# A change to a kernel

A Trainium2 kernel in Tile for eight cores. Each change is traced through the code before it is run; then its result is given, and at the end why.

## The inputs

From the reference program:

~~~python
D_MODEL = 1024
BATCH = 1
SEQ = 256
DEPTH = 2
MOBA_HEADS = 8
MOBA_HEAD_DIM = 64
MOBA_WIDTH = MOBA_HEADS * MOBA_HEAD_DIM
MOBA_BLOCK = 256
MOBA_TOPK = 3
ROPE_THETA = 10000.0
RET_HEADS = 4
RET_QK_DIM = 128
RET_V_DIM = 256
RET_QK_WIDTH = RET_HEADS * RET_QK_DIM
RET_V_WIDTH = RET_HEADS * RET_V_DIM
RET_CHUNK = 256
PEER_N_KEYS = 128
PEER_N_EXPERTS = PEER_N_KEYS * PEER_N_KEYS
PEER_HEADS = 8
PEER_KEY_DIM = 256
PEER_TOPK = 16
PEER_TOKEN_CHUNK = 128
DN_ALPHA = (2.0 * DEPTH) ** 0.25
DN_BETA = (8.0 * DEPTH) ** -0.25
LN_EPS = 1e-5
NEG = -1e30
IN_SIZES = (MOBA_WIDTH, MOBA_WIDTH, MOBA_WIDTH, RET_QK_WIDTH, RET_QK_WIDTH, RET_V_WIDTH, RET_V_WIDTH, D_MODEL, D_MODEL)
IN_WIDTH = sum(IN_SIZES)
SPLIT_POINTS = tuple(int(v) for v in np.cumsum(IN_SIZES)[:-1])
kernel_name = 'hybrid_moba_retnet_peer_deepnorm'
_drawn_inputs = setup_float32
def setup_float32(seed: int = 0) -> dict:
    key = jax.random.key(0)
    ks = jax.random.split(key, 14)
    f32 = jnp.float32
    offsets = np.concatenate([[0], np.cumsum(IN_SIZES)])
    col_scale = np.ones((IN_WIDTH,), np.float32)
    col_scale[offsets[2]:offsets[3]] = DN_BETA
    col_scale[offsets[5]:offsets[6]] = DN_BETA
    x = jax.random.normal(ks[0], (BATCH, SEQ, D_MODEL), f32)
    w_in = jax.random.normal(ks[1], (DEPTH, D_MODEL, IN_WIDTH), f32) * (D_MODEL ** -0.5) * jnp.asarray(col_scale)
    w_moba_out = jax.random.normal(ks[2], (DEPTH, MOBA_WIDTH, D_MODEL), f32) * (MOBA_WIDTH ** -0.5) * DN_BETA
    w_ret_out = jax.random.normal(ks[3], (DEPTH, RET_V_WIDTH, D_MODEL), f32) * (RET_V_WIDTH ** -0.5) * DN_BETA
    w_out = jax.random.normal(ks[4], (DEPTH, D_MODEL, D_MODEL), f32) * (D_MODEL ** -0.5) * DN_BETA
    ln1_g = 1.0 + 0.02 * jax.random.normal(ks[5], (DEPTH, D_MODEL), f32)
    ln1_b = 0.02 * jax.random.normal(ks[6], (DEPTH, D_MODEL), f32)
    peer_w_query = jax.random.normal(ks[7], (DEPTH, D_MODEL, PEER_HEADS * PEER_KEY_DIM), f32) * (D_MODEL ** -0.5)
    peer_sub_keys = jax.random.normal(ks[8], (DEPTH, 2, PEER_N_KEYS, PEER_KEY_DIM // 2), f32) * ((PEER_KEY_DIM // 2) ** -0.5)
    peer_u = jax.random.normal(ks[9], (DEPTH, PEER_N_EXPERTS, D_MODEL), f32) * (D_MODEL ** -0.5)
    peer_v = jax.random.normal(ks[10], (DEPTH, PEER_N_EXPERTS, D_MODEL), f32) * DN_BETA
    ln2_g = 1.0 + 0.02 * jax.random.normal(ks[11], (DEPTH, D_MODEL), f32)
    ln2_b = 0.02 * jax.random.normal(ks[12], (DEPTH, D_MODEL), f32)
    return {'x': x, 'w_in': w_in, 'w_moba_out': w_moba_out, 'w_ret_out': w_ret_out, 'w_out': w_out,
            'ln1_g': ln1_g, 'ln1_b': ln1_b, 'peer_w_query': peer_w_query, 'peer_sub_keys': peer_sub_keys,
            'peer_u': peer_u, 'peer_v': peer_v, 'ln2_g': ln2_g, 'ln2_b': ln2_b}
def setup_float32(seed=0):
    import zlib
    import numpy as np
    out = dict(_drawn_inputs(seed))
    spreads = {}
    factors = {}
    for name, (base, spread) in spreads.items():
        noise = np.random.default_rng([zlib.crc32(name.encode()), seed]).standard_normal(out[name].shape)
        drawn = base * np.exp(spread * noise) if base else spread * noise
        out[name] = __import__('jax').numpy.asarray(drawn.astype(out[name].dtype))
    for name, factor in factors.items():
        out[name] = (out[name] * factor).astype(out[name].dtype)
    return out
def setup_inputs():
    return {k: jnp.asarray(v).astype(jnp.bfloat16) for k, v in setup_float32(0).items()}
~~~

## The kernel

This version passes the check below. Parts that the changes do not touch are left out, as marked.

~~~python
import math
import numpy as np
import ml_dtypes
import concourse.bass as bass
from concourse import mybir
from concourse.kernels.custom_comms import mesh
BF = mybir.dt.bfloat16
F32 = mybir.dt.float32
U16 = mybir.dt.uint16
A = mybir.AluOpType
F = mybir.ActivationFunctionType
X = mybir.AxisListType.X
GROUPS = [list(range(8))]
DEPTH = 2
ALPHA = (2.0 * DEPTH) ** 0.25
# ... lines 16 to 26 left out
def _tables():
# ... lines 28 to 36 left out
    decay = np.where(diff >= 0, np.exp(log_g[:, None, None] * np.maximum(diff, 0.0)), 0.0) * 128 ** -0.5
    mask = np.where(pos[None, :] <= pos[:, None], 0.0, NEG).reshape(2, 128, 256).transpose(1, 0, 2).reshape(128, 512)
    sel = np.zeros((8, 128, 16), np.float32)
    for r in range(8):
        for q in range(16):
            sel[r, r * 16 + q, q] = 1.0
    b = ml_dtypes.bfloat16
    code = [a * 16 + c for a0, a1, n in CANDS for a in range(a0, a1) for c in range(n)]
    ints = np.concatenate([np.arange(128), np.arange(128), np.array(code)]).astype(np.int32)
    small = np.concatenate([np.eye(128), mask, sel.sum(0), np.full((128, 128), 1.0 / 1024.0)], axis=1).astype(b)
    return dict(rope=tab, decay=decay.reshape(4, 2, 128, 256).transpose(0, 2, 1, 3).reshape(4, 128, 512).astype(np.float32),
                sel=sel.astype(b), small=small, ints=np.tile(ints[None], (128, 1)))
def kernel(tc, ins, outs):
    nc = tc.nc
    pid = nc.sync.partition_id()
    pv = nc.vector.partition_id()
    tabs = {k: nc.inline_tensor(v, name="tab_" + k) for k, v in _tables().items()}
    from contextlib import ExitStack
    ET = mybir.EngineType
    with ExitStack() as es:
        cp = es.enter_context(tc.sbuf_pool(name="const", bufs=1))
        wp = es.enter_context(tc.sbuf_pool(name="wts", bufs=1))
        up = es.enter_context(tc.sbuf_pool(name="ustage", bufs=6))
        sp = es.enter_context(tc.sbuf_pool(name="work", bufs=1))
# ... lines 61 to 63 left out
        def mm():
            return pm.tile([128, 512], F32, name="mm")
        def ut():
            return pu.tile([128, 1024], BF, name="ut")
        small = cp.tile([128, 784], BF, name="small")
        ident, mask, selq, onesb = small[:, 0:128], small[:, 128:640], small[:, 640:656], small[:, 656:784]
# ... lines 70 to 79 stand in the diff
                    after(dma, old)
                    break
            recent.append((dma, cost))
            return dma
        xin = [sp.tile([128, 1024], BF, name=f"xin{t}", tag=("P0", "P1")[t]) for t in range(2)]
        for t in range(2):
            nc.sync.dma_start(out=xin[t][:], in_=ins["x"][0].rearrange("(r h i) d -> h r i d", h=2, i=16)[t])
        W = [dict() for _ in range(DEPTH)]
        def load_mixer(l, load):
            w = W[l]
            wi = ins["w_in"][l]
            def cols(c0, n):
                return wi[:, bass.ds(c0, n)].rearrange("(c p) n -> p c n", p=128)
# ... lines 93 to 107 stand in the diff
            load(nc.sync.dma_start(out=g[:, :, 0:128], in_=cols(4608 + pid * 128, 128)), 1.4)
            load(nc.sync.dma_start(out=g[:, :, 128:256], in_=cols(5632 + pid * 128, 128)), 1.4)
        def load_outs(l, load):
            w = W[l]
            ro = wp.tile([128, 8, 128], BF, name="wRO")
            w["RO"] = ro
            load(nc.sync.dma_start(out=ro[:], in_=ins["w_ret_out"][l][:, bass.ds(pid * 128, 128)].rearrange("(c p) n -> p c n", p=128)), 1.4)
            mo = wp.tile([128, 8, 128], BF, name="wMO")
            w["MO"] = mo
            for k in range(2):
                load(nc.sync.dma_start(out=mo[k * 64:(k + 1) * 64], in_=ins["w_moba_out"][l][:, bass.ds(pid * 128, 128)].rearrange("(c p) n -> p c n", p=64)))
            wo = wp.tile([128, 1024], BF, name="wO")
            w["O"] = wo
            load(nc.sync.dma_start(out=wo[:], in_=ins["w_out"][l][bass.ds(pid * 128, 128), :]))
        def load_q(l, gate=None):
            w = W[l]
            wq = wp.tile([128, 8, 256], BF, name="wQ")
            w["Q"] = wq
            for k in range(2):
                paced(nc.sync.dma_start(out=wq[:, 4 * k:4 * k + 4], in_=ins["peer_w_query"][l][k * 512:(k + 1) * 512, bass.ds(pid * 256, 256)].rearrange("(c p) n -> p c n", p=128)), gate=gate if k == 0 else None)
            sk = wp.tile([128, 2, 128], BF, name="wK")
            w["K"] = sk
            paced(nc.sync.dma_start(out=sk[:], in_=ins["peer_sub_keys"][l].rearrange("k p d -> p k d")))
        def load_u(l, k0, k1, gate=None):
            us = W[l].setdefault("U", [])
            for k in range(k0, k1):
                u = up.tile([128, 1024], BF, name="wU")
                us.append(u)
                paced(nc.sync.dma_start(out=u[:], in_=ins["peer_u"][l][k * 128:(k + 1) * 128]), gate=gate if k == k0 else None)
        def load_v(l, k0, k1, gate=None):
            if k0 == 0:
                W[l]["V"] = wp.tile([128, 16, 1024], BF, name="wV")
            for k in range(k0, k1):
                paced(nc.sync.dma_start(out=W[l]["V"][:, k], in_=ins["peer_v"][l][k * 128:(k + 1) * 128]), gate=gate if k == k0 else None)
        def free_load(dma, cost=0):
# ... lines 143 to 163 stand in the diff
        nc.gpsimd.iota(iota16[:], [[1, 16], [0, 16]], base=0, channel_multiplier=0, allow_small_or_imprecise_dtypes=True)
        ones = cp.tile([128, 128], F32, name="ones")
        nc.vector.memset(ones[:], 1.0 / 1024.0)
        scrap = cp.tile([128, 2], F32, name="scrap")
        mhalf = cp.tile([128, 2], F32, name="mhalf")
        nc.vector.memset(mhalf[:], -0.5)
        nc.vector.memset(scrap[:, bass.ds(pv % 2, 1)], 0.0)
        def warm(n, rhs):
            ps = mm()
            for _ in range(n):
                nc.tensor.matmul(ps[:, 0:rhs.shape[-1]], ident, rhs, start=True, stop=True)
        xc = sp.tile([128, 8, 256], BF, name="xc", tag="ohi")
        for t in range(2):
            ps = ut()
            for c in range(8):
# ... lines 179 to 185 stand in the diff
            ps = ut()
            for c in range(8):
                nc.tensor.transpose(ps[:, c * 32:(c + 1) * 32], xown[:, c * 128:(c + 1) * 128], ident[:32, :32])
            nc.vector.tensor_copy(xs0[:].rearrange("p h c i -> p c h i"), ps[:, 0:256].rearrange("p (c h i) -> p c h i", c=8, h=2))
            ps = ut()
            nc.tensor.transpose(ps[:, 0:64], lnrow[:], ident[:64, :64])
            nc.vector.tensor_copy(ln[:], ps[:, 0:64])
            gains = ln[:].rearrange("p (n g) -> p n g", n=2)[:, :, 0:16]
            nc.vector.tensor_scalar(out=gains, in0=gains, scalar1=C2, scalar2=None, op0=A.mult)
        def lnpar(which, l):
            o = which * 16 + l * 8
            return ln[:, o:o + 8]
        def transpose_keys(l):
            ps = ut()
            for k in range(2):
                nc.tensor.transpose(ps[:, k * 128:(k + 1) * 128], W[l]["K"][:, k], ident)
            kt = wp.tile([128, 2, 128], BF, name="wKT")
            W[l]["KT"] = kt
            nc.scalar.copy(kt[:].rearrange("p k e -> p (k e)"), ps[:, 0:256])
        todo = []
        def fill(n, engines="a"):
            for k in range(n):
                if not todo:
                    return
                l, i = todo.pop(0)
                if i == 0:
                    W[l]["UT"] = wp.tile([128, 8, 16, 128], BF, name="wUT")
                ps = ut()
                for c in range(8):
                    nc.tensor.transpose(ps[:, c * 128:(c + 1) * 128], W[l]["U"][i][:, c * 128:(c + 1) * 128], ident)
                src = ps[:].rearrange("p (c e) -> p c e", c=8)
                (nc.vector.tensor_copy if engines[k % len(engines)] == "v" else nc.scalar.copy)(W[l]["UT"][:, :, i], src)
# ... lines 218 to 221 left out
        def mixer(l, xt, xall, xs):
# ... lines 223 to 225 left out
            t12s = [sp.tile([128, 2, 384], BF, name=f"t12_{t}", tag=f"P{t}") for t in range(2)]
            th = sp.tile([128, 2, 128], F32, name="th", tag="tky0")
            qkT = sp.tile([128, 2, 256], BF, name="qkT")
            mqk = sp.tile([64, 2, 256], BF, name="mqk")
# ... lines 230 to 268 stand in the diff
                nc.scalar.activation(th[:, t], bps[t][:, 320:448], F.Tanh, scale=0.5)
                nc.vector.scalar_tensor_tensor(out=sg[:, t], in0=th[:, t], scalar=1.0, in1=bps[t][:, 320:448], op0=A.add, op1=A.mult)
            mS, mp, mz, mdg, mpt, mpT = ([None] * 2 for _ in range(6))
            def scores(t):
                mS[t] = S = mm()
                nc.tensor.matmul(S[:, 0:256], mqk[:, 0, t * 128:(t + 1) * 128], mqk[:, 1, :], start=True, stop=False)
                nc.tensor.matmul(S[:, 0:256], ident, mask[:, t * 256:(t + 1) * 256], start=False, stop=True)
            def expo(t):
                n = 256
                nm = sp.tile([128, 1], F32, name=f"nm{t}")
                nc.vector.tensor_reduce(out=nm[:], in_=mS[t][:, 0:n], axis=X, op=A.max, negate=True)
                mp[t] = sp.tile([128, 256], BF, name=f"p{t}")
                mz[t] = sp.tile([128, 1], F32, name=f"z{t}")
                nc.scalar.activation(mp[t][:, 0:n], mS[t][:, 0:n], F.Exp, bias=nm[:], accum_out=mz[t][:])
            def diag(t):
                rz = sp.tile([128, 1], F32, name=f"rz{t}")
                nc.vector.reciprocal(rz[:], mz[t][:])
                mdg[t] = sp.tile([128, 128], BF, name=f"dg{t}")
                nc.vector.tensor_scalar(out=mdg[t][:], in0=ident, scalar1=rz[:], scalar2=None, op0=A.mult)
            def probs(t):
                mpt[t] = pt = mm()
                for k in range(2):
                    nc.tensor.matmul(pt[:, k * 128:(k + 1) * 128], mp[t][:, k * 128:(k + 1) * 128], mdg[t][:], start=True, stop=True)
                mpT[t] = sp.tile([128, 256], BF, name=f"pT{t}")
                nc.scalar.copy(mpT[t][:], pt[:, 0:256])
# ... lines 294 to 297 left out
            def ret_scores():
                sps = mm()
                for m in range(2):
                    nc.tensor.matmul(sps[:, m * 256:(m + 1) * 256], qkT[:, 1, m * 128:(m + 1) * 128], qkT[:, 0, :], start=True, stop=True)
                return sps
            def ret_decay(sps):
                sv = sps[:].rearrange("p (m c) -> p m c", m=2)
                for t in range(2):
                    cs = slice(t * 128, (t + 1) * 128)
                    nc.vector.tensor_tensor(out=sT[:, :, cs], in0=sv[:, :, cs], in1=decay[:, :, cs], op=A.mult)
            mv = sp.tile([128, 2, 2], F32, name="mv")
            yps = [None] * 2
            def ret_y(t):
                yps[t] = yp = mm()
                for m in range(2):
                    nc.tensor.matmul(yp[:, 0:256], sT[:, m, t * 128:(t + 1) * 128], vv[:, m, 0:256], start=(m == 0), stop=(m == 1))
            def ret_stats(t):
                st = sp.tile([128, 6], F32, name=f"st{t}")
                nc.vector.bn_stats(st[:], yps[t][:, 0:256])
                nc.vector.bn_aggr(mv[:, t], st[:])
            rs = sp.tile([128, 2], F32, name="rs")
            def ret_rs():
                ve = sp.tile([128, 2], F32, name="ve")
                nc.vector.tensor_scalar(out=ve[:], in0=mv[:, :, 1], scalar1=EPS, scalar2=None, op0=A.add)
                nc.gpsimd.tensor_tensor(out=rs[:], in0=ve[:], in1=mhalf[:], op=A.pow)
            def ret_norm():
                yr0s = []
                for t in range(2):
                    yr0 = sp.tile([128, 128], F32, name=f"yr0{t}")
                    yr0s.append(yr0)
                    nc.vector.scalar_tensor_tensor(out=yr0[:], in0=yps[t][:, bass.ds((pv % 2) * 128, 128)], scalar=mv[:, t, 0:1], in1=sg[:, t], op0=A.subtract, op1=A.mult)
                psT = ut()
                for t in range(2):
# ... lines 331 to 337 stand in the diff
                    gp[0] = mm()
                last = None
                for c in range(8):
# ... lines 341 to 436 stand in the diff
                for n in range(2):
                    op = mm()
# ... lines 439 to 451 stand in the diff
            def bi_(a):
                return a.unsqueeze(2).to_broadcast([128, H, 8, 16])
            def bc_(a):
                return a.unsqueeze(1).unsqueeze(3).to_broadcast([128, H, 8, 16])
# ... lines 456 to 467 stand in the diff
            e2 = sps[:, 32:32 + n].rearrange("p (h i) -> p h i", h=H)
            nc.tensor.matmul(sps[:, 0:n], ones[:], part[:].rearrange("p h i -> p (h i)"), start=True, stop=True)
            for c in range(8):
                nc.tensor.matmul(sps[:, 32:32 + n], onesb, sq[:, :, c, :], start=(c == 0), stop=(c == 7))
# ... lines 472 to 476 left out
            nc.vector.tensor_tensor(out=y[:], in0=a[:], in1=a[:], op=A.mult)
            nc.vector.scalar_tensor_tensor(out=v[:], in0=e2, scalar=EPS, in1=y[:], op0=A.add, op1=A.subtract)
            nc.vector.tensor_tensor(out=d[:], in0=z, in1=bi_(a[:]), op=A.subtract)
            nc.vector.tensor_scalar(out=y[:].bitcast(I32), in0=v[:].bitcast(I32), scalar1=-0.5, scalar2=float(0x5f3759df), op0=A.mult, op1=A.add)
            nc.vector.tensor_tensor(out=a[:], in0=y[:], in1=y[:], op=A.mult)
            nc.vector.tensor_tensor(out=a[:], in0=a[:], in1=v[:], op=A.mult)
            nc.vector.tensor_tensor(out=d[:], in0=d[:], in1=bc_(lnpar(gi, l)), op=A.mult)
            nc.vector.scalar_tensor_tensor(out=a[:], in0=a[:], scalar=K1, in1=a[:], op0=A.add, op1=A.mult)
            nc.vector.scalar_tensor_tensor(out=y[:], in0=a[:], scalar=K0, in1=y[:], op0=A.add, op1=A.mult)
            nc.vector.tensor_tensor(out=d[:], in0=d[:], in1=bi_(y[:]), op=A.mult)
# ... lines 487 to 494 stand in the diff
            v = sp.tile([128, 2, 16], F32, name=f"tv{p}")
            nc.vector.scalar_tensor_tensor(out=ky[:].bitcast(I32), in0=Ss[p][:, 0:256].bitcast(I32), scalar=-128, in1=ints[:, 0:256], op0=A.bitwise_and, op1=A.bitwise_or)
            yield
# ... lines 498 to 503 left out
            yield
            cd = sp.tile([128, NC], F32, name=f"tcd{p}")
            o = 0
            for a0, a1, n in CANDS:
                m = (a1 - a0) * n
                nc.vector.tensor_tensor(out=cd[:, o:o + m].rearrange("p (a b) -> p a b", b=n), in0=v[:, 0, a0:a1].unsqueeze(2).to_broadcast([128, a1 - a0, n]),
                                        in1=v[:, 1, 0:n].unsqueeze(1).to_broadcast([128, a1 - a0, n]), op=A.add)
                o += m
            nc.vector.scalar_tensor_tensor(out=cd[:].bitcast(I32), in0=cd[:].bitcast(I32), scalar=-256, in1=ints[:, 256:256 + NC], op0=A.bitwise_and, op1=A.bitwise_or)
            yield
# ... lines 514 to 520 left out
            yield
# ... lines 522 to 540 left out
            pay = sp.tile([128, 16, 3], BF, name=f"tpay{p}")
# ... lines 542 to 559 left out
        def peer(l, zt, finish, following=None):
            w = W[l]
            zt, fetch = zt
            x = sp.tile([128, 2, 8, 16], F32, name="xs")
# ... lines 564 to 576 left out
            xa = sp.tile([128, 2, 8, 16], F32, name="xa")
# ... lines 578 to 583 left out
            def query(p, k, src, first):
                for c in range(8):
                    ins_ = nc.tensor.matmul(qps[p][k][:, 0:128], w["Q"][:, c, k * 128:(k + 1) * 128], src[:, :, p, c, :],
                                            start=(first and c == 0), stop=(not first and c == 7))
                return ins_
            def split_hi(p, k):
                nc.scalar.copy(qh[:, k, p], qps[p][k][:, 0:128])
            def split_lo(p, k):
                nc.vector.tensor_tensor(out=ql[:, k, p], in0=qps[p][k][:, 0:128], in1=qh[:, k, p], op=A.subtract)
            def search(p):
                S = mm()
                for k in range(2):
                    for i, src in enumerate((qh, ql)):
                        nc.tensor.matmul(S[:, k * 128:(k + 1) * 128], src[:, k, p], w["KT"][:, k], start=(i == 0), stop=(i == 1))
# ... lines 598 to 604 left out
            def hidden(i):
                if i % 2 == 0:
                    hps[0] = mm()
# ... lines 608 to 611 left out
                if i % 2 == 1:
                    pend.append((i, hp))
            query(0, 0, xh, True)
# ... lines 615 to 621 stand in the diff
                split_lo(0, k)
            query(1, 1, xh, True)
            query(1, 0, xl, False)
# ... lines 625 to 628 left out
            def steps(g, n):
                for _ in range(n):
                    if next(g, 0) == 0:
# ... lines 632 to 636 left out
            steps(tops[0], 2)
            for k in range(2):
                split_lo(1, k)
# ... lines 640 to 646 stand in the diff
                steps(tops[0], 5 if i == 2 else 99)
                hidden(i)
                if i >= 5:
# ... lines 650 to 652 left out
            def spread(p):
                ai = pays[p]
                kp = mm()
                for s in range(3):
                    nc.tensor.matmul(kp[:, s * 16:(s + 1) * 16], ai[:, :, :, s].rearrange("p h k -> p (h k)"), sel[:], start=True, stop=True)
# ... lines 658 to 664 stand in the diff
                yield
                for b in range(4):
                    def bq(s):
                        return ijg[:, s, 4 * b:4 * b + 4].unsqueeze(1).to_broadcast([128, 128, 4])
                    nc.vector.tensor_tensor(out=ohi[:, b], in0=iotaj[:], in1=bq(0), op=A.is_equal)
                    nc.vector.tensor_tensor(out=ohj[:, b], in0=iotaj[:], in1=bq(1), op=A.is_equal)
                    nc.vector.tensor_tensor(out=ohi[:, b], in0=ohi[:, b], in1=bq(2), op=A.mult)
                    wpz = mm()
                    for q in range(4):
                        nc.tensor.matmul(wpz[:, q * 128:(q + 1) * 128], ohj[:, b, :, q], ohi[:, b, :, q], start=True, stop=True)
                    nc.scalar.copy(ws[:, :, 4 * b:4 * b + 4].rearrange("p i q -> p q i"), wpz[:].rearrange("p (q i) -> p q i", q=4))
                    if b == 3:
# ... lines 677 to 679 left out
                        if p == 0 and l + 1 < DEPTH:
                            load_u(l + 1, 0, 6)
                    yield
            spreads = [spread(0), spread(1)]
            next(spreads[0])
# ... lines 685 to 696 stand in the diff
            gv = G[:].rearrange("p i (r h q) -> p i r h q", r=8, h=2)
            xo = sp.tile([128, 2, 8, 16], F32, name="xo")
            hio = sp.tile([128, 2, 16, 8], BF, name="hio")
# ... lines 700 to 702 left out
            def gated(p):
                P = sp.tile([128, 16, 128], BF, name=f"P{p}")
                Ps.append(P)
                for i4 in range(4):
                    sl = slice(i4 * 4, i4 * 4 + 4)
                    gated_ops.append(nc.vector.tensor_tensor(out=P[:, sl].rearrange("p i (r q) -> p i r q", r=8), in0=gv[:, sl, :, p, :],
                                            in1=wrs[p][:, :, sl, :].rearrange("p r i q -> p i r q"), op=A.mult))
            def reduce_(p):
                rc = rc2[:, p]
                fp = mm()
                for c in range(8):
                    first = nc.tensor.matmul(fp[:, c * 16:c * 16 + 16], rc[:, c * 128:(c + 1) * 128], selq, start=True, stop=True)
                zp = sp.tile([128, 1, 8, 16], F32, name=f"zp{p}")
                nc.vector.tensor_tensor(out=zp[:, 0].rearrange("p c i -> p (c i)"), in0=fp[:, 0:128], in1=xa[:, p].rearrange("p c i -> p (c i)"), op=A.add)
                norm = layernorm(zp[:], 1, 2, 3, l, xo[:, p:p + 1], hio[:, p:p + 1].rearrange("p h i c -> p h c i"), f"b{p}", lambda: finish(p, hio))
                next(norm)
                yield first
                yield from norm
            ob2 = sp.tile([128, 2, 1024], BF, name="ob")
            spots = ((0, 4), (0, 9), (0, 12), (0, 15), (1, 2))
            gated(0)
            if l + 1 < DEPTH:
                gates = [gated_ops[0]]
# ... lines 726 to 732 stand in the diff
                if p == 1:
                    gated(1)
                    if l + 1 < DEPTH:
                        nc.scalar.activation(scrap[:], mhalf[:], F.Exp)
                ob = ob2[:, p]
                for n in range(2):
                    op = mm()
                    for i in range(16):
                        if p == 0 and (n, i) in spots:
                            next(spreads[1])
                        if p == 1 and n == 1 and i == 2:
                            red = reduce_(0)
                            next(red)
                        if p == 1 and n == 1 and i == 7:
                            next(red)
                        nc.tensor.matmul(op[:], Ps[p][:, i], w["V"][:, i, n * 512:(n + 1) * 512], start=(i == 0), stop=(i == 15))
# ... lines 749 to 767 stand in the diff
            if p == 0:
                xgs.append(sp.tile([128, 2, 128, 8], BF, name="xg", tag="ohj"))
            xg = xgs[0][:, p]
            allgather(xg.rearrange("p (r i) c -> p r (i c)", r=8), hio[:, p].rearrange("p i c -> p (i c)"), "R p f -> S p R f", "ac"[p])
        def output(p, hio):
# ... lines 773 to 780 left out
            allgather(fa[:, p], fo, "R p f -> S p R f", "ac"[p])
            nc.sync.dma_start(out=outs[0][0].rearrange("(r h i) d -> h i r d", h=2, i=16)[p], in_=fa[:, p])
        todo.extend((0, i) for i in range(16))
# ... lines 784 to 789 stand in the diff
~~~

## The check

Each version is built for the chip and then run in the instruction-level simulator with its race detector on. The run must end, and the outputs must be finite and agree with the reference within bounds. A version can fail by a data race, a semaphore race, a deadlock, NaN or inf, wrong values, a read of memory that it has not written, or a refusal by the build. The simulator fills memory that was never written with NaN and refuses most reads of bytes that still belong to an earlier tile. Tile gives a tile its slot at its first write; tiles of one tag take their slots in the order in which the code first writes them, while other ready work may be reordered; a deadlock over slots is found when the kernel is built. The race detector takes semaphore waits and drains, with what follows from them, as order. Queue order serves between TensorE's matmuls and transposes, except in the row-tile case below; on another engine it does not order a compute instruction's write after an earlier compute instruction's read, whatever the distance. It also counts as data races, when nothing orders them, two engines on one PSUM bank and 32-partition quadrant, reads included; two matmuls from different row tiles of one tiling mode into one bank and quadrant; and two Pool instructions in which different Q7 cores both read or both write the same 16 partitions, the cores being counted from each operand's start partition. A wait on an engine's compute instruction covers its earlier compute instructions. Most reads of SBUF or PSUM bytes last written under another tensor's name are refused, padding included.

## Change 1, to the kernel above

~~~diff
--- before.py
+++ after.py
@@ -70,10 +70,10 @@
         recent = []
         def after(dma, ins):
             tc.add_manual_dep(dma.ins, ins.ins.name, mybir.DependencyInfo(mybir.DependencyClass.Sync, mybir.DependencyReason.DATA), reason="pace")
-        def paced(dma, cost=0.8, gate=None):
+        def paced(dma, cost=0.8, gate=None, window=2.5):
             if gate is not None:
                 after(dma, gate)
-            left = 2.5 - cost
+            left = window - cost
             for old, c in reversed(recent):
                 left -= c
                 if left < 0:
@@ -93,15 +93,17 @@
             a = wp.tile([128, 8, 384], BF, name="wA")
             w["A"] = a
             load(nc.sync.dma_start(out=a[:, :, 0:128], in_=cols(1536 + (pid // 2) * 128, 128)), 1.4)
+            if l == 0:
+                nc.sync.dma_start(out=rope[:].rearrange("p t c -> p (t c)"), in_=tabs["rope"][:, :])
             load(nc.sync.dma_start(out=a[:, :, 128:256], in_=cols(2048 + (pid // 2) * 128, 128)), 1.4)
             load(nc.sync.dma_start(out=a[:, :, 256:320], in_=cols(pid * 64, 64)))
             load(nc.sync.dma_start(out=a[:, :, 320:384], in_=cols(512 + pid * 64, 64)))
-            if l == 0:
-                nc.sync.dma_start(out=rope[:].rearrange("p t c -> p (t c)"), in_=tabs["rope"][:, :])
             b = wp.tile([128, 8, 448], BF, name="wB")
             w["B"] = b
             load(nc.sync.dma_start(out=b[:, :, 0:256], in_=cols(2560 + (pid // 2) * 256, 256)), 1.5)
             load(nc.sync.dma_start(out=b[:, :, 256:320], in_=cols(1024 + pid * 64, 64)))
+            if l == 0:
+                nc.sync.dma_start(out=decay[:].rearrange("p t c -> p (t c)"), in_=tabs["decay"][bass.ds(pid // 2, 1)].rearrange("o p c -> p (o c)"))
             load(nc.sync.dma_start(out=b[:, :, 320:448], in_=cols(3584 + pid * 128, 128)), 1.4)
             g = wp.tile([128, 8, 256], BF, name="wG")
             w["G"] = g
@@ -143,21 +145,18 @@
             return dma
         nc.scalar.dma_start(out=small[:], in_=tabs["small"][:, :])
         rope = cp.tile([128, 2, 288], F32, name="rope")
+        decay = cp.tile([128, 2, 256], F32, name="decay")
         load_mixer(0, free_load)
-        xown = sp.tile([32, 1024], BF, name="xown", tag="wsend")
-        nc.sync.dma_start(out=xown[:], in_=ins["x"][0, bass.ds(pid * 32, 32), :])
-        decay = cp.tile([128, 2, 256], F32, name="decay")
-        nc.sync.dma_start(out=decay[:].rearrange("p t c -> p (t c)"), in_=tabs["decay"][bass.ds(pid // 2, 1)].rearrange("o p c -> p (o c)"))
+        def ahead(dma, cost=0.8):
+            return paced(dma, cost, window=4.5)
+        load_outs(0, ahead)
+        xown = sp.tile([32, 1024], BF, name="xown", tag="ob")
+        ahead(nc.sync.dma_start(out=xown[:], in_=ins["x"][0, bass.ds(pid * 32, 32), :]), 0.2)
         lnrow = cp.tile([64, 128], BF, name="lnrow")
         for i, n in enumerate(("ln1_g", "ln1_b", "ln2_g", "ln2_b")):
-            nc.scalar.dma_start(out=lnrow[i * 16:(i + 1) * 16], in_=ins[n].rearrange("l (c p) -> (l c) p", p=128))
-        load_outs(0, free_load)
+            ahead(nc.sync.dma_start(out=lnrow[i * 16:(i + 1) * 16], in_=ins[n].rearrange("l (c p) -> (l c) p", p=128)), 0.1)
         sel = cp.tile([128, 16], BF, name="sel")
-        nc.sync.dma_start(out=sel[:], in_=tabs["sel"][bass.ds(pid, 1)].rearrange("o p c -> p (o c)"))
         ints = cp.tile([128, 256 + NC], I32, name="ints")
-        nc.sync.dma_start(out=ints[:], in_=tabs["ints"][:, :])
-        load_q(0)
-        load_u(0, 0, 16)
         iotaj = cp.tile([128, 128, 4], BF, name="iotaj")
         nc.gpsimd.iota(iotaj[:], [[1, 128], [0, 4]], base=0, channel_multiplier=0, allow_small_or_imprecise_dtypes=True)
         iota16 = cp.tile([128, 16, 16], BF, name="iota16")
@@ -179,7 +178,7 @@
                 nc.tensor.transpose(ps[:, c * 128:(c + 1) * 128], xin[t][:, c * 128:(c + 1) * 128], ident)
             dst = xc[:, :, t * 128:(t + 1) * 128]
             src = ps[:].rearrange("p (c r) -> p c r", c=8)
-            (nc.vector.tensor_copy if t == 0 else nc.scalar.copy)(dst, src)
+            nc.vector.tensor_copy(dst, src)
         ln = cp.tile([128, 64], F32, name="ln")
         xs0 = sp.tile([128, 2, 8, 16], F32, name="xo")
         def late_setup():
@@ -230,39 +229,43 @@
             sT = sp.tile([128, 2, 256], BF, name="sT")
             pay = sp.tile([128, 384], BF, name="pay")
             aps, bps = [None] * 2, [None] * 2
-            def proj_a(t):
-                aps[t] = ap = mm()
-                for c in range(8):
-                    first = nc.tensor.matmul(ap[:, 0:384], xt(t, c), w["A"][:, c], start=(c == 0), stop=(c == 7))
-                return first
-            def rope_(t):
-                ap, t12 = aps[t], t12s[t]
-                ar = ap[:, 0:256].rearrange("p (b j s) -> p b j s", b=2, s=2)
-                am = ap[:, 256:384].rearrange("p (h s j) -> p h s j", h=2, s=2)
-                def pairs(i):
-                    return t12[:, i, 0:256].rearrange("p (b j s) -> p b j s", b=2, s=2)
+            def proj_a(t, o=0, n=384, c0=0, c1=8):
+                if o == 0 and c0 == 0:
+                    aps[t] = mm()
+                for c in range(c0, c1):
+                    nc.tensor.matmul(aps[t][:, o:o + n], xt(t, c), w["A"][:, c, o:o + n], start=(c == 0), stop=(c == 7))
+            def rope_halves(t):
+                am = aps[t][:, 256:384].rearrange("p (h s j) -> p h s j", h=2, s=2)
                 def halves(i):
-                    return t12[:, i, 256:384].rearrange("p (h s j) -> p h s j", h=2, s=2)
+                    return t12s[t][:, i, 256:384].rearrange("p (h s j) -> p h s j", h=2, s=2)
                 nc.vector.tensor_tensor(out=halves(0), in0=am, in1=rope[:, t, 192:224].unsqueeze(1).unsqueeze(1).to_broadcast([128, 2, 2, 32]), op=A.mult)
                 nc.vector.tensor_tensor(out=halves(1)[:, :, ::-1], in0=am,
                                         in1=rope[:, t, 224:288].rearrange("p (s j) -> p s j", s=2).unsqueeze(1).to_broadcast([128, 2, 2, 32]), op=A.mult)
-                nc.vector.tensor_tensor(out=pairs(0), in0=ar, in1=rope[:, t, 0:64].unsqueeze(1).unsqueeze(3).to_broadcast([128, 2, 64, 2]), op=A.mult)
+            def rope_pairs(t, b0, b1):
+                n = b1 - b0
+                ar = aps[t][:, b0 * 128:b1 * 128].rearrange("p (b j s) -> p b j s", b=n, s=2)
+                def pairs(i):
+                    return t12s[t][:, i, b0 * 128:b1 * 128].rearrange("p (b j s) -> p b j s", b=n, s=2)
+                nc.vector.tensor_tensor(out=pairs(0), in0=ar, in1=rope[:, t, 0:64].unsqueeze(1).unsqueeze(3).to_broadcast([128, n, 64, 2]), op=A.mult)
                 nc.vector.tensor_tensor(out=pairs(1)[:, :, :, ::-1], in0=ar,
-                                        in1=rope[:, t, 64:192].rearrange("p (j s) -> p j s", s=2).unsqueeze(1).to_broadcast([128, 2, 64, 2]), op=A.mult)
-            def rope_sum(t):
-                pm_, pr = mm(), mm()
+                                        in1=rope[:, t, 64:192].rearrange("p (j s) -> p j s", s=2).unsqueeze(1).to_broadcast([128, n, 64, 2]), op=A.mult)
+            def sum_moba(t):
+                pm_ = mm()
                 for b in range(2):
                     for i in range(2):
                         nc.tensor.matmul(pm_[0:64, b * 128:(b + 1) * 128], t12s[t][:, i, 256 + b * 64:320 + b * 64], ident, start=(i == 0), stop=(i == 1))
-                nc.scalar.copy(mqk[:, :, t * 128:(t + 1) * 128], pm_[0:64, 0:256].rearrange("p (b e) -> p b e", b=2))
+                nc.scalar.copy(mqk[:, :, t * 128:(t + 1) * 128], pm_[0:64, 0:256].rearrange("p (b r) -> p b r", b=2))
+            def sum_ret(t):
+                pr = mm()
                 for b in range(2):
                     for i in range(2):
                         nc.tensor.matmul(pr[:, b * 128:(b + 1) * 128], t12s[t][:, i, b * 128:(b + 1) * 128], ident, start=(i == 0), stop=(i == 1))
-                nc.vector.tensor_copy(qkT[:, :, t * 128:(t + 1) * 128], pr[:, 0:256].rearrange("p (b e) -> p b e", b=2))
-            def proj_b(t):
-                bps[t] = bp = mm()
-                for c in range(8):
-                    nc.tensor.matmul(bp[:, 0:448], xt(t, c), w["B"][:, c], start=(c == 0), stop=(c == 7))
+                nc.vector.tensor_copy(qkT[:, :, t * 128:(t + 1) * 128], pr[:, 0:256].rearrange("p (b r) -> p b r", b=2))
+            def proj_b(t, o=0, n=448, c0=0, c1=8):
+                if o == 0 and c0 == 0:
+                    bps[t] = mm()
+                for c in range(c0, c1):
+                    nc.tensor.matmul(bps[t][:, o:o + n], xt(t, c), w["B"][:, c, o:o + n], start=(c == 0), stop=(c == 7))
             def values(t):
                 nc.scalar.copy(vv[:, t], bps[t][:, 0:320])
             def silu(t):
@@ -331,7 +334,7 @@
                     yr = sp.tile([128, 128], BF, name=f"yr{t}")
                     nc.vector.tensor_scalar(out=yr[:], in0=yr0s[t][:], scalar1=rs[:, t:t + 1], scalar2=0.5, op0=A.mult, op1=A.mult)
                     nc.tensor.transpose(psT[:, t * 128:(t + 1) * 128], yr[:], ident)
-                nc.vector.tensor_copy(pay[:, 0:256], psT[:, 0:256])
+                return nc.vector.tensor_copy(pay[:, 0:256], psT[:, 0:256])
             gp = [None]
             def gate(b):
                 if b == 0:
@@ -341,96 +344,111 @@
                     last = nc.tensor.matmul(gp[0][:, b * 256:(b + 1) * 256], w["G"][:, c, b * 128:(b + 1) * 128], xall(c), start=(c == 0), stop=(c == 7))
                 return last
             if l == 0:
-                yield
-                proj_a(0)
-                rope_(0)
-                proj_a(1)
-                rope_(1)
-                rope_sum(0)
-                rope_sum(1)
+                for b in range(2):
+                    for t in range(2):
+                        proj_a(t, b * 128, 128)
+                        rope_pairs(t, b, b + 1)
+                for t in range(2):
+                    proj_a(t, 256, 128)
+                    rope_halves(t)
+                for t in range(2):
+                    sum_moba(t)
+                for t in range(2):
+                    sum_ret(t)
                 scores(0)
                 scores(1)
-                sps = ret_scores()
                 expo(0)
                 expo(1)
-                ret_decay(sps)
-                proj_b(0)
-                diag(0)
-                diag(1)
-                values(0)
-                probs(0)
-                proj_b(1)
-                silu(0)
-                values(1)
-                probs(1)
-            else:
-                proj_a(0)
-                proj_b(0)
-                yield
-                rope_(0)
-                rope_sum(0)
-                values(0)
-                silu(0)
-                first = proj_a(1)
-                load_u(l, 6, 9, first)
-                load_q(l)
-                load_u(l, 9, 16)
-                rope_(1)
-                proj_b(1)
-                silu(1)
-                rope_sum(1)
-                values(1)
                 sps = ret_scores()
-                scores(0)
-                scores(1)
-                ret_decay(sps)
-                expo(0)
-                expo(1)
-            ret_y(0)
-            ret_y(1)
-            gate(0)
-            ret_stats(0)
-            ret_stats(1)
-            ret_rs()
-            if l > 0:
+                for t in range(2):
+                    proj_b(t, 0, 320)
+                    values(t)
                 diag(0)
                 diag(1)
                 probs(0)
                 probs(1)
+                ret_decay(sps)
+                ret_y(0)
+                ret_y(1)
+                for t in range(2):
+                    proj_b(t, 320, 128)
+                    silu(t)
+                ret_stats(0)
+                ret_stats(1)
+                ret_rs()
             else:
+                proj_a(0, c1=4)
+                yield
+                proj_a(0, c0=4)
+                proj_b(0)
+                yield
+                rope_halves(0)
+                rope_pairs(0, 0, 2)
+                sum_moba(0)
+                sum_ret(0)
+                values(0)
+                silu(0)
+                proj_a(1)
+                rope_halves(1)
+                rope_pairs(1, 0, 2)
+                proj_b(1, c1=6)
+                sum_moba(1)
+                sum_ret(1)
+                proj_b(1, c0=6)
+                sps = ret_scores()
+                scores(0)
+                scores(1)
+                values(1)
+                ret_decay(sps)
+                expo(0)
+                expo(1)
                 silu(1)
+                ret_y(0)
+                ret_y(1)
+                gate(0)
+                ret_stats(0)
+                ret_stats(1)
+                ret_rs()
+                diag(0)
+                diag(1)
+                probs(0)
+                probs(1)
             attend(0, mm())
             attend(1, mm())
-            ret_norm()
+            sent = ret_norm()
             ag = sp.tile([128, 8, 384], BF, name="agy", tag="G")
             allgather(ag[:], pay[:], "R p f -> S p R f", "a")
+            if l == 0:
+                paced(nc.sync.dma_start(out=sel[:], in_=tabs["sel"][bass.ds(pid, 1)].rearrange("o p c -> p (o c)")), 0.1, sent)
+                load_u(0, 0, 3)
+                load_q(0)
+                paced(nc.sync.dma_start(out=ints[:], in_=tabs["ints"][:, :]), 0.5)
+                load_u(0, 3, 16)
+                load_v(0, 0, 16)
+                gate(0)
             gate(1)
-            if l == 0:
-                late_setup()
-            transpose_keys(l)
             tg = sp.tile([128, 512], F32, name="tg", tag="wsend")
             nc.scalar.activation(tg[:], gp[0][:], F.Tanh, scale=0.5)
-            xa = sp.tile([128, 2, 8, 16], F32, name="xa")
-            nc.vector.tensor_scalar(out=xa[:], in0=xs[:], scalar1=ALPHA, scalar2=None, op0=A.mult)
-            if l == 0:
-                load_v(0, 0, 16)
-                fill(2, "va")
-            else:
-                fill(4, "va")
-            br = mm()
-            for R in range(8):
-                nc.tensor.matmul(br[:, 0:256], w["RO"][:, R], ag[:, R, 0:256], start=(R == 0), stop=(R == 7))
+            if l > 0:
+                fill(3, "va")
             ba = [mm(), mm()]
             for R in range(8):
                 for t in range(2):
                     nc.tensor.matmul(ba[t][:, 0:128], w["MO"][t * 64:(t + 1) * 64, R], ag[t * 64:(t + 1) * 64, R, 256:384], start=(R == 0), stop=(R == 7))
+            br = [mm(), mm()]
+            for t in range(2):
+                for R in range(8):
+                    nc.tensor.matmul(br[t][:, 0:128], w["RO"][:, R], ag[:, R, t * 128:(t + 1) * 128], start=(R == 0), stop=(R == 7))
             g12 = sp.tile([128, 512], F32, name="g12", tag="wrecv0")
             g1, g2 = g12[:, 0:256], g12[:, 256:512]
             mg = sp.tile([128, 2, 8, 16], BF, name="mg")
-            nc.vector.scalar_tensor_tensor(out=g2, in0=tg[:, 256:512], scalar=1.0, in1=br[:, 0:256], op0=A.add, op1=A.mult)
             for t in range(2):
-                nc.vector.scalar_tensor_tensor(out=g1[:, t * 128:(t + 1) * 128], in0=tg[:, t * 128:(t + 1) * 128], scalar=1.0, in1=ba[t][:, 0:128], op0=A.add, op1=A.mult)
-                nc.vector.tensor_tensor(out=mg[:, t].rearrange("p r i -> p (r i)"), in0=g1[:, t * 128:(t + 1) * 128], in1=g2[:, t * 128:(t + 1) * 128], op=A.add)
+                cs = slice(t * 128, (t + 1) * 128)
+                nc.vector.scalar_tensor_tensor(out=g1[:, cs], in0=tg[:, cs], scalar=1.0, in1=ba[t][:, 0:128], op0=A.add, op1=A.mult)
+            for t in range(2):
+                cs = slice(t * 128, (t + 1) * 128)
+                nc.vector.scalar_tensor_tensor(out=g2[:, cs], in0=tg[:, 256 + t * 128:384 + t * 128], scalar=1.0, in1=br[t][:, 0:128], op0=A.add, op1=A.mult)
+                nc.vector.tensor_tensor(out=mg[:, t].rearrange("p r i -> p (r i)"), in0=g1[:, cs], in1=g2[:, cs], op=A.add)
             ms = sp.tile([128, 2, 1024], BF, name="ms", tag="wsend")
             mr = sp.tile([128, 2, 1024], BF, name="mr", tag="wrecv1")
             for p in range(2):
@@ -439,13 +457,19 @@
                     nc.tensor.matmul(op[:], mg[:, p].rearrange("p r i -> p (r i)"), w["O"][:, n * 512:(n + 1) * 512], start=True, stop=True)
                     (nc.scalar.copy if n == 0 else nc.vector.tensor_copy)(ms[:, p, n * 512:(n + 1) * 512], op[:])
                 alltoall(mr[:, p], ms[:, p], "bc"[p], "R (S q) n -> S (R q) n")
-            fill(3, "vaa")
+            if l == 0:
+                late_setup()
+            transpose_keys(l)
+            xa = sp.tile([128, 2, 8, 16], F32, name="xa")
+            nc.vector.tensor_scalar(out=xa[:], in0=xs[:], scalar1=ALPHA, scalar2=None, op0=A.mult)
+            fill(3, "va")
             zt = sp.tile([128, 2, 8, 16], F32, name="zt")
             def fetch(p):
                 mx = mm()
                 for c in range(8):
-                    nc.tensor.matmul(mx[:, c * 16:c * 16 + 16], mr[:, p, c * 128:(c + 1) * 128], selq, start=True, stop=True)
+                    got = nc.tensor.matmul(mx[:, c * 16:c * 16 + 16], mr[:, p, c * 128:(c + 1) * 128], selq, start=True, stop=True)
                 nc.vector.scalar_tensor_tensor(out=zt[:, p].rearrange("p c i -> p (c i)"), in0=mx[:, 0:128], scalar=0.5, in1=xa[:, p].rearrange("p c i -> p (c i)"), op0=A.mult, op1=A.add)
+                return got
             yield zt, fetch
         def layernorm(z, H, gi, bi, l, x, hi, tag, between, fetch=None):
             n = 16 * H
@@ -456,12 +480,13 @@
             sq = sp.tile([128, H, 8, 16], BF, name="lnsq" + tag)
             part = sp.tile([128, H, 16], F32, name="lnpart" + tag)
             for h in range(H):
-                if fetch:
-                    fetch(h)
+                got = fetch(h) if fetch else None
                 nc.scalar.activation(sq[:, h], z[:, h], F.Square)
                 nc.vector.tensor_reduce(out=part[:, h], in_=z[:, h].rearrange("p c i -> p i c"), axis=X, op=A.add)
             if H == 2:
                 nc.scalar.activation(scrap[:], mhalf[:], F.Gelu_apprx_tanh)
+                if l > 0:
+                    load_v(l, 0, 3, got)
             yield
             sps = mm()
             m = sps[:, 0:n].rearrange("p (h i) -> p h i", h=H)
@@ -487,8 +512,7 @@
             nc.vector.tensor_tensor(out=hi, in0=d[:], in1=bc_(lnpar(bi, l)), op=A.add)
             yield
             between()
-            nc.vector.tensor_tensor(out=x, in0=d[:], in1=bc_(lnpar(bi, l)), op=A.add)
-            yield
+            yield nc.vector.tensor_tensor(out=x, in0=d[:], in1=bc_(lnpar(bi, l)), op=A.add)
         def topk(l, p, Ss, pays):
             ky = sp.tile([128, 256], F32, name=f"tky{p}")
             k2 = sp.tile([128, 2, 128], F32, name=f"tk2{p}")
@@ -615,7 +639,7 @@
             query(0, 1, xh, True)
             ins_ = query(1, 0, xh, True)
             if l > 0:
-                load_v(l, 0, 9, ins_)
+                load_v(l, 3, 12, ins_)
             for k in range(2):
                 query(0, k, xl, False)
                 split_hi(0, k)
@@ -640,7 +664,7 @@
             hidden(1)
             Ss[1] = search(1)
             flush()
-            early = 8 if l else 6
+            early = 7 if l else 6
             for i in range(2, early):
                 if l == 0:
                     fill(1)
@@ -658,7 +682,7 @@
                 ijg = sp.tile([128, 3, 16], BF, name=f"ijg{p}")
                 got = nc.vector.tensor_copy(ijg[:].rearrange("p s q -> p (s q)"), kp[:, 0:48])
                 if l > 0 and p == 0:
-                    load_v(l, 9, 16, got)
+                    load_v(l, 12, 16, got)
                 ohj = sp.tile([128, 4, 128, 4], BF, name="ohj")
                 ohi = sp.tile([128, 4, 128, 4], BF, name="ohi")
                 ws = sp.tile([128, 128, 16], BF, name="wsend")
@@ -685,12 +709,14 @@
             for b in range(4):
                 if b < 3:
                     hidden(early + b)
-                    if l == 0 and b < 2:
+                    if l == 0:
                         fill(1)
                 next(spreads[0])
                 if b != 2:
                     flush()
             steps(tops[1], 99)
+            if l == 0:
+                fill(1)
             for i in range(early + 3, 16):
                 hidden(i)
             flush()
@@ -726,7 +752,6 @@
                 def load(dma, cost=0.8):
                     return paced(dma, cost, gates.pop() if gates else None)
                 load_mixer(l + 1, load)
-                load_outs(l + 1, paced)
                 todo.extend((l + 1, i) for i in range(16))
             red = None
             for p in range(2):
@@ -749,19 +774,26 @@
                     nc.scalar.copy(ob[:, n * 512:n * 512 + 512], op[:])
                 alltoall(rc2[:, p], ob, "bd"[p], "R (S q) n -> S (R q) n")
             next(red)
+            mix = None
             if l + 1 < DEPTH:
-                fill(4)
+                fill(4, "vava")
+                warm(3, small[:, 128:640])
+                mix = following(xo)
             red = reduce_(1)
             next(red)
-            if l + 1 < DEPTH:
-                warm(2, small[:, 128:640])
-            next(red)
-            if l + 1 < DEPTH:
-                warm(4, small[:, 128:640])
-                mix = following(xo)
+            if mix:
                 next(mix)
             next(red)
-            return mix if l + 1 < DEPTH else None
+            if mix:
+                next(mix)
+                fill(1)
+            gate = next(red)
+            if mix:
+                load_u(l + 1, 6, 9, gate)
+                load_outs(l + 1, paced)
+                load_q(l + 1)
+                load_u(l + 1, 9, 16)
+            return mix
         xgs, fos = [], []
         fas = []
         def next_x(p, hio):
@@ -784,6 +816,5 @@
         def later(xo):
             return mixer(1, lambda t, c: xgs[0][:, t, :, c], lambda c: xgs[0][:, :, :, c], xo)
         mix = mixer(0, lambda t, c: xc[:, c, t * 128:(t + 1) * 128], lambda c: xc[:, c, :], xs0)
-        next(mix)
         mix = peer(0, next(mix), next_x, later)
         peer(1, next(mix), output)
~~~

### Trace

1. Hunks in order.
 - `paced` gains `window`.
 - `load_mixer`: the rope DMA moves, and the decay DMA moves in.
 - Setup: `ahead` (window 4.5) takes `load_outs`, `xown` (tag wsend to ob) and `lnrow`. The `sel`, `ints`, Q and U loads leave this place.
 - The `xc` copies both go to `nc.vector`.
 - `proj_a`, `proj_b`, rope and sum are split by column and by c.
 - `ret_norm` returns its copy.
 - The mixer is reordered, with an extra yield at l=1, `br` in two PSUM tiles, and `late_setup` and `transpose_keys` moved later.
 - `fetch` returns a matmul; `layernorm` loads V 0..2 and its last yield carries a value.
 - V ranges, `early` (8 to 7) and fill places change.
 - The peer tail interleaves `mix` with `reduce_(1)` and loads U, outs and Q there.
 - One `next(mix)` at the bottom is removed.

2. Generator counts. Mixer 0 now yields only `zt, fetch`, and `peer(0, next(mix), ...)` takes it. Mixer 1 yields twice before `zt`. The tail's two `next(mix)` use those, and `peer(1, next(mix), output)` takes the third. `reduce_` takes Y1 itself and yields `first`. Then come the yield after `hi` and the last one, so three `next(red)` per p in the printed lines, both before and after. `gate = next(red)` gets the `nc.vector.tensor_tensor` through `yield from`. The counts agree.

3. Does mixer 1 read xg too early? The `next(red)` before `following(xo)` finishes `reduce_(0)`, whose `between()` runs `next_x(0)` and appends `xgs[0]`. The first `next(mix)` runs `proj_a(0, c1=4)`, reading `xgs[0][:, 0, :, c]`, which is the p=0 half. The second runs c=4..7 and `proj_b(0)`, also t=0. `proj_a(1)` is in the third, after the last `next(red)` ran `next_x(1)`. `xa` reads `xs` (xo) there too, after both halves of xo are written. Closed by that order.

4. Accumulation. In mixer 0, `proj_a(0,0,128)` runs start to stop, `proj_a(1,0,128)` goes to another tile, then `proj_a(0,128,128)` starts a group in the first bank. The Trainium skill's PSUM page says a start clears bits over the bank but not data. Group 0 is already stopped, so columns 0:128 survive. `rope_pairs(0,0,1)` reading that bank is a recorded earlier access of the same tile, so the later matmul waits. In `proj_b`, columns 0:320 finish before 320:448 start; `o=320` allocates nothing. In mixer 1 the halves c=0..3 and 4..7, and 0..5 and 6..7, keep one group: start only at c=0, stop only at c=7, and nothing else writes that tile between. The intervening `sum_moba(1)` and `sum_ret(1)` take their own tiles.

5. Shapes. `rope_pairs(t,b,b+1)`: 128 columns as (1,64,2), rope slices 0:64 and 64:192 broadcast to [128,1,64,2]. With b0=0,b1=2 it is the old expression. The halves keep 256:384. `sum_moba` reads 256:384 and `sum_ret` 0:256, both after their writes. In `g2`, t=1 uses tg 384:512 with `br[1]` 0:128; each instruction has one PSUM operand. Legal.

6. PSUM slots (pool sizes are left out). Mixer 0 holds bps0 and bps1 until `silu`, while pt0, pt1, yp0, yp1 come. Could a pt tile wait on `sps`, whose reader `ret_decay` is later in the code? `ret_decay` needs `sps` and `decay`, not pt, and the DVE work written before it, `diag(0)` and `diag(1)` included, does not need pt either, so it can be scheduled. `silu` needs `proj_b(t,320,128)`, which writes an already held tile. Holding bps0, bps1, yp0, yp1 together is four. In the tail fp, aps0, sps, bps0 are four, and none waits on a later tile. `ba` and `br` are four, with gp freed by the tanh; mixer 1's bps1, sps, S0, S1 are also four. No cycle appears in the printed lines.

7. Row tiles. `ba[0]` uses rows 0..63 and `ba[1]` rows 64..127, in separate tiles and so in separate banks; `br` has K=128 in two more. No shared bank arises.

8. `xown` under tag ob. It is written by its DMA and read in `late_setup`, now after `tg` and `ms` of tag wsend. Under the old tag that would cross the wsend order; under ob the next tile is `ob2`, first written in peer. The 2048 bytes fit a 4096-byte slot. `xs0` is written in `late_setup`, and `xa` follows it. `lnrow`, `ln` and gains are used only in peer. K is loaded by `load_q(0)` before `transpose_keys(0)`. Every reader follows its writer.

9. Is every UT block filled before `hidden` reads it? Visible fills at l=0 were 2+3, then 4, then 2: 11. Now 3, then 4, then 3, then 1: 11. At l=1 before: 4+4+3 = 11; now 4+1+3+3 = 11. Any left-out fills are unchanged and make up the rest. Order at l=0: three precede `hidden(0)`; `hidden(2)` sees 4, `hidden(5)` sees 7, `hidden(6)` 7, `hidden(7)` 8, `hidden(8)` 9, each at least i+1. `hidden(9..15)` come after all 11 plus the left-out ones, the same total. With `early` 7, `hidden(7..9)` run in the loop, then 10..15; none is skipped.

10. U slots (six) and pacing. Does a load wait on a fill which waits on a later load? At l=0 the order is sel, U0..2, Q, K, ints, U3..15, V. U6 waits for fill 0, which needs only U0 and ident; V is used only by the output matmuls. `load_u(1,0,6)` is now issued before the final `fill(1)` at l=0, so U1_5 may wait for it; that fill's transposes need no load later than U15. At l=1 `load_u(1,6,9)` needs slots freed by `fill(4)`; outs and Q sit ahead of U9..15. U11 waits for fill 5, in mixer 1 after the allgather; its PE predecessors need G, not U11. V1 follows U15, which needs fill 9 in mixer 1. No loop.

11. V ranges: 0..2 in `layernorm` at H==2, then 3..11, then 12..15, complete and creating the tile at k0=0 first. `got` is h=1's matmul if `fetch` is passed, else None, both accepted. U lists: 0..5, 6..8, 9..15 in order; the tail's `fill(4)` and `fill(1)` use U0..4, already listed.

12. `rope` and `decay` tiles exist before `load_mixer(0, free_load)` runs, and their DMAs precede readers. `sel` and `ints` get DMAs in mixer 0 before `spread` and `topk`. `lnrow`'s four DMAs cover 64 partitions. `w["RO"]`, `["MO"]`, `["O"]` of layer 1 are set at the end of peer 0, ahead of the third `next(mix)`.

13. Weighing: no fault follows from the printed lines. The riskiest access is the early t=0 projection of layer 1 against the second half's gather, closed by `xgs[0][:, p]` with p=0 already gathered by the preceding `next(red)`. Next is the fill count, which closes at 11 against 11. What remains is slot counts in left-out lines. The forecast is a pass.

Verdict before the run: it passes the check (chance of passing: 86 in 100).

### Result

The version passed the check.

## Why change 1 passed

A near version deadlocked:

~~~text
concourse.bass_interp.DeadlockException: Deadlock detected!
Tile tg_481 (needed by I-482, InstActivation from kernel.py::431) is waiting for a slot of tag 'wsend' of pool 'work' (bufs=1); all of that tag's slots are held by xown_147.
Tile wU_427 (needed by I-428, InstDMACopy from kernel.py::138) is waiting for a slot of tag 'wU' (without tag= or offset=, a tile's tag is its name) of pool 'ustage' (bufs=6); all of that tag's slots are held by wU_409, wU_411, wU_413, wU_421, wU_423, wU_425.
If the tiles on a line above must be live at the same time, raise bufs= for their tag or give some of them another tag.
[cut]
~~~

From that version to this one:

~~~diff
--- before.py
+++ after.py
@@ -151,5 +151,5 @@
             return paced(dma, cost, window=4.5)
         load_outs(0, ahead)
-        xown = sp.tile([32, 1024], BF, name="xown", tag="wsend")
+        xown = sp.tile([32, 1024], BF, name="xown", tag="ob")
         ahead(nc.sync.dma_start(out=xown[:], in_=ins["x"][0, bass.ds(pid * 32, 32), :]), 0.2)
         lnrow = cp.tile([64, 128], BF, name="lnrow")
@@ -463,5 +463,5 @@
             xa = sp.tile([128, 2, 8, 16], F32, name="xa")
             nc.vector.tensor_scalar(out=xa[:], in0=xs[:], scalar1=ALPHA, scalar2=None, op0=A.mult)
-            fill(2, "va")
+            fill(3, "va")
             zt = sp.tile([128, 2, 8, 16], F32, name="zt")
             def fetch(p):
@@ -710,5 +710,5 @@
                 if b < 3:
                     hidden(early + b)
-                    if l == 0 and b < 2:
+                    if l == 0:
                         fill(1)
                 next(spreads[0])
@@ -716,4 +716,6 @@
                     flush()
             steps(tops[1], 99)
+            if l == 0:
+                fill(1)
             for i in range(early + 3, 16):
                 hidden(i)
~~~

The easiest place to break is `xown`. Its only reader, the transpose in `late_setup()`, now stands after `tg`, `ms`, the branch matmuls and the `alltoall` calls. The line that keeps this right is `xown = sp.tile([32, 1024], BF, name="xown", tag="ob")`: the next tile of that tag, `ob2`, is first written in `peer`, after the transpose.

The near version kept `tag="wsend"`. The message says `tg_481` waits for a `wsend` slot (bufs=1) held by `xown_147`. The deciding rule comes from the message and from Tile's slot order: a one-slot tag is freed only after its holder's last use, read or write, here the transpose that reads `xown`. `xown`'s reader stands behind work that needs `tg`: `mg` needs `tg`, and the `op` matmuls need `mg`. Likely TensorE had stopped there. The cut message does not name that link.

The second line fits. Six `wU` tiles are held and `wU_427`, which by order is layer 0's seventh block, needs fill 0, which comes still later. The added fills (visible layer 0 count 8 in the near version, 11 here) do not touch that first wait. With only the tag changed: not run. In the original kernel `late_setup()` stood before `tg`, which protected the shared tag. The build gave no program for the near version.

On a chip. No chip run of this version is shown, and a pass in the simulator leaves that open.

The trace in hindsight. The forecast was right. Step 8 decided it: it saw that the old tag "would cross the wsend order" and that `ob2` comes later.

Step 10 is false in "fill 0, which needs only U0 and ident": fill 0 also takes a `ut` tile first written after the two of `late_setup()` and the one of `transpose_keys(0)`, so it follows `xown`, `lnrow` and `K` as well. The near version's second line fits that dependence but does not name it: it says only that no `wU` slot had come free.

Step 8 is also false in "`lnrow`, `ln` and gains are used only in peer": `late_setup()`, which runs in mixer 0, reads `lnrow` and writes `ln` and the gains, and only the reads through `lnpar` come in `peer`. The forecast does not turn on it, since the `lnrow` loads stand before `late_setup()`.

The recounts hold: 11 visible fills before and after in each layer, three `next(red)` per p, 2048 bytes into a 4096-byte slot.

Step 6 rested on left-out pool sizes and step 9 on left-out fills. The pass settles both: the slots at the build, the fills in the simulator.

To carry over. When a tile's last reader is moved later in a kernel, list the tiles of its tag that are first written before the new place. If the tag has one slot, any such tile whose users precede the reader can close a cycle.
